# A change to a kernel

A Trainium2 kernel in Tile. Each change is traced through the code before it is run; then its result is given, and at the end why.

## The inputs

From the reference program:

~~~python
D_MODEL = 2048
BATCH = 1
SEQ = 256
DEPTH = 1
CHUNK = 64
Q_BLOCK = 128
ATT_HEADS = 4
ATT_HEAD_DIM = 128
ATT_V_DIM = 2 * ATT_HEAD_DIM
ATT_WIDTH = ATT_HEADS * ATT_V_DIM
ROPE_THETA = 10000.0
CONV_CH = D_MODEL - ATT_WIDTH
CONV_WIDTH = 31
QK_COLS = ATT_HEADS * 2 * ATT_HEAD_DIM
IN_COLS = 2 * QK_COLS + ATT_WIDTH + 2 * CONV_CH
MIX_WIDTH = ATT_WIDTH + CONV_CH
FFN_HIDDEN = int(math.ceil(8 * D_MODEL / 3 / 256) * 256)
EPS = 1e-6
LN_EPS = 1e-5
kernel_name = "hybrid_diffattn_conformerconv_block"
_drawn_inputs = setup_inputs
def setup_inputs(seed: int = 0) -> dict:
    key = jax.random.key(seed)
    ks = jax.random.split(key, 20)
    f32 = jnp.float32
    L = DEPTH
    d = ATT_HEAD_DIM
    nrm = lambda k, shape, s: jax.random.normal(k, shape, f32) * s
    return {
        "x": jax.random.normal(ks[0], (BATCH, SEQ, D_MODEL), f32),
        "norm1_g": 1.0 + nrm(ks[1], (L, D_MODEL), 0.02),
        "w_in": nrm(ks[2], (L, D_MODEL, IN_COLS), D_MODEL ** -0.5),
        "q_norm_g": 1.0 + nrm(ks[3], (L, d), 0.02),
        "k_norm_g": 1.0 + nrm(ks[4], (L, d), 0.02),
        "lambda_q1": nrm(ks[5], (L, d), 0.1),
        "lambda_k1": nrm(ks[6], (L, d), 0.1),
        "lambda_q2": nrm(ks[7], (L, d), 0.1),
        "lambda_k2": nrm(ks[8], (L, d), 0.1),
        "subln_g": 1.0 + nrm(ks[9], (L, ATT_V_DIM), 0.02),
        "conv_w": nrm(ks[10], (L, CONV_WIDTH, 1, CONV_CH), CONV_WIDTH ** -0.5),
        "conv_b": nrm(ks[11], (L, CONV_CH), 0.02),
        "conv_ln_g": 1.0 + nrm(ks[12], (L, CONV_CH), 0.02),
        "conv_ln_b": nrm(ks[13], (L, CONV_CH), 0.02),
        "w_out": nrm(ks[14], (L, MIX_WIDTH, D_MODEL), MIX_WIDTH ** -0.5),
        "norm2_g": 1.0 + nrm(ks[15], (L, D_MODEL), 0.02),
        "w_gate": nrm(ks[16], (L, D_MODEL, FFN_HIDDEN), D_MODEL ** -0.5),
        "w_up": nrm(ks[17], (L, D_MODEL, FFN_HIDDEN), D_MODEL ** -0.5),
        "w_down": nrm(ks[18], (L, FFN_HIDDEN, D_MODEL), FFN_HIDDEN ** -0.5),
    }
def setup_inputs(seed=0):
    import zlib
    import numpy as np
    out = dict(_drawn_inputs(seed))
    spreads = {}
    factors = {'norm1_g': 2.857,
     'q_norm_g': 5.88,
     'k_norm_g': 5.66,
     'lambda_k2': 3.823,
     'subln_g': 5.333,
     'conv_b': 3.369,
     'conv_ln_g': 6.362,
     'conv_ln_b': 7.004,
     'norm2_g': 4.373}
    for name, (base, spread) in spreads.items():
        noise = np.random.default_rng([zlib.crc32(name.encode()), seed]).standard_normal(out[name].shape)
        drawn = base * np.exp(spread * noise) if base else spread * noise
        out[name] = __import__('jax').numpy.asarray(drawn.astype(out[name].dtype))
    for name, factor in factors.items():
        out[name] = (out[name] * factor).astype(out[name].dtype)
    return out
~~~

## The kernel

This version passes the check below. Parts that the changes do not touch are left out, as marked.

~~~python
import math
from collections import deque
from contextlib import ExitStack
import numpy as np
import concourse.bass as bass
import concourse.tile as tile
from concourse import mybir
from concourse.masks import make_identity
from concourse._compat import with_exitstack
F32 = mybir.dt.float32
F32R = mybir.dt.float32r
AF = mybir.ActivationFunctionType
ALU = mybir.AluOpType
AX = mybir.AxisListType
P = 128
D = 2048
S = 256
NM = S // P
CHUNK = 64
H = 4
DH = 128
E = 2 * DH
CC = 1024
NCT = CC // P
W = 31
FF = 5632
KD = D // P
N = 512
LINE = 128
EPS = 1e-6
LN_EPS = 1e-5
LAMBDA_INIT = 0.8 - 0.6 * math.exp(0.0)
THETA = 10000.0
MASKED = -3.0e38
ROWS = (("norm1_g", "g1", KD), ("norm2_g", "g2", KD), ("subln_g", "sg", 2),
        ("conv_b", "cb", NCT), ("conv_ln_g", "lg", NCT), ("conv_ln_b", "lb", NCT))
VECS = ("q_norm_g", "k_norm_g", "lambda_q1", "lambda_k1", "lambda_q2", "lambda_k2")
NR = sum(n for _, _, n in ROWS)
AT = {key: sum(n for _, _, n in ROWS[:i]) for i, (_, key, _) in enumerate(ROWS)}
NK = 2
WARM = 17
XLOADS = {0: range(0, 1), 1: range(1, 4), 3: range(4, 8), 5: range(8, 12), 7: range(12, 16)}
XSQUARES = 4
XWHOLE = 40
FIRST_CUTS = (1, 1)
OPENING = KD // NK + 1
CONV_TILES = 2
AHEAD = 2
RAW_BUFS = 5
AUX = 4
LAG = (3, 2, 6)
HL_BUFS = 3
KTILE_US = 1.30
TAP_US = 0.396
CHAIN_US = 0.127
LO_US = 0.568
FGROUPS = (4, 4, 3)
HK = KD // 2
NS = 4
REST = [k for k in range(KD) if k % HK >= NS]
TWOS = [tuple(REST[i : i + 2]) for i in range(0, len(REST), 2)]
BY_DMA = dict(g=TWOS[:2], u=TWOS[1::2])
ORDER = "sggsggsuusuu"
FIRST_ORDER = "gsggsgsuusuu"
HD = N // P
NDS = (4, 4, 2)
DORDERS = {4: (ORDER, ORDER), 3: ("gguusggsuu", "gggsgsuuuu")}
DOWN_BY_DMA = {4: (dict(g=(1,), u=(1, 3)), dict(g=(0, 1), u=(1, 3))), 3: (dict(g=(), u=()),) * 2}
Q1, Q6, Q7, Q5, Q2, Q4, Q3, QX = range(8)
PRODUCTS = ((Q6, 5, 1), (Q7, 6, 2), (Q5, 4, 3), (Q4, 3, 0), (Q1, 0, 5), (Q2, 1, 6), (Q3, 2, 4))
SUMMED = 4
HI_AHEAD, LO_AHEAD = 3, 2
PAIR_AHEAD = 6
FIRSTS = [sum(FGROUPS[: g + 1]) for g in range(len(FGROUPS))]
def rope_constants():
    inv = np.float32(THETA) ** (-np.arange(0, DH, 2, dtype=np.float32) / np.float32(DH))
    ang = np.arange(S, dtype=np.float32)[:, None] * inv[None, :].astype(np.float32)
    c, s = np.cos(ang), np.sin(ang)
    return np.ascontiguousarray(
        np.stack([np.concatenate([c, c], -1), np.concatenate([-s, s], -1)], 1).astype(np.float32)
    )
def w_in_columns():
    q, k, v, a, g = (np.arange(1024) + 1024 * i for i in range(5))
    c = CONV_TILES * P
    conv = [part[i : i + c] for i in range(0, CC, c) for part in (g, a)]
    return np.concatenate([*conv, k[:N], q[:N], k[N:], q[N:], v])
# ... lines 87 to 91 left out
):
    nc = tc.nc
    PSUM = bass.MemoryType.PSUM
    act, dve, pool, pe, sp = nc.scalar, nc.vector, nc.gpsimd, nc.tensor, nc.sync
    const = ctx.enter_context(tc.tile_pool(name="const", bufs=1))
    lhs = ctx.enter_context(tc.tile_pool(name="lhs", bufs=KD // 2))
    wp = ctx.enter_context(tc.tile_pool(name="wp", bufs=4))
    early = ctx.enter_context(tc.tile_pool(name="early", bufs=2))
    prestack = ExitStack()
    pre = prestack.enter_context(tc.tile_pool(name="pre", bufs=2))
    small = prestack.enter_context(tc.tile_pool(name="small", bufs=4))
    acc_ps = ctx.enter_context(tc.tile_pool(name="acc", bufs=4, space=PSUM))
    aux_ps = ctx.enter_context(tc.tile_pool(name="aux", bufs=AUX, space=PSUM))
    h = [pre.tile([P, D], F32, tag=f"h{m}", name=f"h{m}", bufs=1) for m in range(NM)]
    away = ctx.enter_context(tc.tile_pool(name="away", bufs=1, space=bass.MemoryType.DRAM))
    hd = [away.tile([P, D], F32, tag=f"hd{m}", name=f"hd{m}") for m in range(NM)]
    ident = const.tile([P, P], F32, tag="ident", name="ident")
    make_identity(nc, ident)
    neghalf = const.tile([P, 8], F32, tag="neghalf", name="neghalf")
    pool.memset(neghalf, -0.5)
    def warm_up(n):
        warm = aux_ps.tile([P, N], F32, tag="aux", name="ps_warm")
        for _ in range(n):
            pe.transpose(warm[:, :P], ident, ident)
    warm_up(WARM)
    cols = const.tile([P, NR], F32, tag="cols", name="cols")
    act.dma_start(out=cols, in_=gains)
    act.copy(small.tile([P, 8], F32, tag="rsq", name="first"), neghalf)
    def col(key, k):
        return cols[:, AT[key] + k : AT[key] + k + 1]
    cw = pre.tile([P, LINE * 2], F32, tag="cw", name="cw", bufs=1)[:, : NCT * W].rearrange("p (c w) -> p c w", c=NCT)
    gcs = {}
    neg_lam = const.tile([P, 1], F32, tag="neg_lam", name="neg_lam")
    rt = pre.tile([P, NM, 2, DH], F32, tag="vb", name="rt")
    gb = pre.tile([P, 2, DH], F32, tag="att", name="gb", bufs=4)
    lamv = pre.tile([P, 4, DH], F32, tag="vc", name="lamv")
    def late_loads():
        sp.dma_start(out=cw.rearrange("p c w -> p (c w)"), in_=conv_w)
        for t, v in ((gb, vecs[:2]), (lamv, vecs[2:])):
            sp.dma_start(out=t, in_=v.rearrange("(o v) d -> o v d", o=1).to_broadcast(list(t.shape)))
        sp.dma_start(out=rt, in_=rope.rearrange("(m p) c d -> p m c d", p=P))
    def late_constants():
        late_loads()
        while not normed:
            yield
        yield from lag(16)
        act.mul(cols[:, AT["sg"] : AT["sg"] + 2], cols[:, AT["sg"] : AT["sg"] + 2], 1.0 - LAMBDA_INIT)
        act.mul(gb[:, 0, :], gb[:, 0, :], 1.0 / math.sqrt(DH))
        hd = DH // 2
        for i, key in enumerate("qk"):
            for m in range(NM):
                t = pre.tile([P, 2, DH], F32, tag=f"gcs{key}{m}", name=f"gcs{key}{m}", bufs=1)
                pool.tensor_tensor(t[:, 0, :], rt[:, m, 0, :], gb[:, i, :], ALU.mult)
                pool.tensor_tensor(t[:, 1, :hd], rt[:, m, 1, :hd], gb[:, i, hd:], ALU.mult)
                pool.tensor_tensor(t[:, 1, hd:], rt[:, m, 1, hd:], gb[:, i, :hd], ALU.mult)
                gcs[key, m] = t
        lp = pre.tile([P, 2, DH], F32, tag="att", name="lp", bufs=4)
        for i in range(2):
            pool.tensor_tensor(lp[:, i, :], lamv[:, 2 * i, :], lamv[:, 2 * i + 1, :], ALU.mult)
        yield from lag(4)
        dve.tensor_reduce(ls, lp, AX.X, ALU.add)
    ls = const.tile([P, 2], F32, tag="ls", name="ls")
    def negative_lambda():
        le = const.tile([P, 2], F32, tag="le", name="le")
        act.activation(le, ls, AF.Exp)
        pool.tensor_tensor(neg_lam, le[:, 1:2], le[:, 0:1], ALU.subtract)
        pool.tensor_scalar(neg_lam, neg_lam, 1.0, -LAMBDA_INIT, ALU.mult, ALU.add)
    def rsqrt_mean(dst, ss, n, eps):
        k = dst.shape[-1]
        t = small.tile([P, 8], F32, tag="rsq", name="rsq")
        pool.tensor_scalar(t[:, :k], ss, 1.0 / n, eps, ALU.mult, ALU.add)
        pool.tensor_tensor(dst, t[:, :k], neghalf[:, :k], ALU.pow)
    halves = {}
    def lhs_pair(pfx, k):
        if k % 2 == 0:
            halves[pfx] = lhs_two(pfx, k)
        return tuple(t[:, k % 2, :] for t in halves[pfx])
    def lhs_two(pfx, k):
        return tuple(lhs.tile([P, 2, S], F32R, tag=f"l{x}", name=f"{pfx}{x}{k}") for x in ("hi", "lo"))
    def split_scaled(pair, src, scale):
        hi, lo = pair
        act.activation(hi, src, AF.Copy, scale=scale)
        dve.scalar_tensor_tensor(lo, src, scale, hi.bitcast(F32), ALU.mult, ALU.subtract)
    running = []
    def start(gen):
        running.append(gen)
    def resume():
        chunks_done[0] += 1
        for g in list(running):
            if next(g, StopIteration) is StopIteration:
                running.remove(g)
    def lag(n):
        for _ in range(n):
            yield
    held = [0]
    def room(n, hold=0):
        while held[0] + n > AUX:
            yield
        held[0] += hold
    side = []
    credit = [0.0]
    turn = [0]
    def spend(us):
        credit[0] -= us
    def run_side():
        credit[0] = min(credit[0] + KTILE_US, KTILE_US)
        while side and credit[0] > 0:
            side_step()
    def side_step():
        two = side[:2]
        turn[0] += 1
        q = two[turn[0] % len(two)]
        spend(TAP_US if len(two) > 1 else TAP_US + CHAIN_US)
        q.popleft()()
        if not q:
            side.remove(q)
    chunks = []
    before = {}
    def block(w, cols, ks, xs, done=None, bkey=None, first=True, last=True, spare=False, cuts=()):
        ks = list(ks)
        cols = [(cols, N)] if isinstance(cols, int) else cols
# ... lines 213 to 224 left out
    def load_chunk(c):
        view = lambda t: t.rearrange("p (k n) -> p k n", n=c["width"])[:, : c["nk"]]
        c["view"] = view
        if c.get("spare_raw"):
            c["raw"] = view(early.tile([P, 4 * N], F32, tag="wb", name="raw")[:, : NK * N])
        else:
            c["raw"] = view(wp.tile([P, NK * N], F32, tag="raw", name="raw", bufs=RAW_BUFS))
        o = 0
        rows = c["w"].rearrange("(k p) n -> p k n", p=P)
        for col, n in c["cols"]:
            sp.dma_start(out=c["raw"][:, :, o : o + n], in_=rows[:, c["rows"], col : col + n])
            o += n
    def round_chunk(c):
        c["hi"] = c["view"](wp.tile([P, NK * N], F32R, tag="whi", name="whi", bufs=HL_BUFS))
        act.copy(c["hi"], c["raw"])
        if c["by_dma"]:
            c["lo"] = c["view"](wp.tile([P, NK * N], F32R, tag="wlo", name="wlo", bufs=HL_BUFS))
            act.activation(c["lo"], c["raw"], AF.Copy, scale=-1.0)
            pool.dma_start(out=c["lo"], in_=c["raw"].bitcast(F32R), accum_op=ALU.add)
    def split_chunk(c):
        if not c["by_dma"]:
            c["lo"] = c["view"](wp.tile([P, NK * N], F32R, tag="wlo", name="wlo", bufs=HL_BUFS))
            dve.tensor_tensor(c["lo"], c["raw"], c["hi"].bitcast(F32), ALU.subtract)
            spend(LO_US * c["nk"] * c["width"] / N)
    def operand(xs, k):
        while (pair := xs(k)) is None:
            while side:
                side_step()
            resume()
        return pair
    accs = {}
    def multiply(c):
        hi, lo = c["hi"], c["lo"]
        key = c["bkey"]
        if c["first"]:
            if c["spare"]:
# ... lines 261 to 263 left out
                accs[key] = [aux_ps.tile([P, N], F32, tag="aux", name="acc") for _ in range(NM)]
            else:
                accs[key] = [acc_ps.tile([P, N], F32, tag="acc", name="acc") for _ in range(NM)]
# ... lines 267 to 269 left out
        def first_half(m, j):
            ms = slice(m * P, (m + 1) * P)
            xhi, xlo = operand(c["xs"], c["k0"] + j)
            pe.matmul(ps[m], xhi[:, ms], hi[:, j, :], start=c["first"] and j == 0, stop=False)
            pe.matmul(ps[m], xlo[:, ms], hi[:, j, :], start=False, stop=False)
        def second_half(m, j):
            ms = slice(m * P, (m + 1) * P)
            xhi, _ = operand(c["xs"], c["k0"] + j)
            pe.matmul(ps[m], xhi[:, ms], lo[:, j, :], start=False, stop=c["last"] and j == nk - 1)
# ... lines 279 to 329 left out
    rstd1 = [const.tile([P, 1], F32, tag=f"rstd1_{m}", name=f"rstd1_{m}") for m in range(NM)]
    def square_sum(src, accum, **kw):
        junk = pre.tile([P, N], F32, tag="junk", name="junk", bufs=1)
        act.activation(junk[:, : src.shape[-1]], src, AF.Square, accum_out=accum, **kw)
    qkT = {key: pre.tile([P, 2 * H, S], F32, tag=f"{key}T", name=f"{key}T", bufs=1) for key in "qk"}
    def x_load(ks):
        half = qkT["qk"[ks[0] // 8]]
        sp.dma_start(out=half[:, ks[0] % 8 : ks[-1] % 8 + 1, :], in_=xt[:, ks[0] : ks[-1] + 1, :])
    def x_split(ks):
        for k in ks:
            xT[k] = lhs_pair("x", k)
            split_scaled(xT[k], qkT["qk"[k // 8]][:, k % 8, :], col("g1", k))
    def x_square(n):
        part = lambda i: qkT["qk"[i // 2]][:, i % 2 * XSQUARES : (i % 2 + 1) * XSQUARES, :]
        act.activation(part(n), part(n), AF.Square)
        if n:
            dve.tensor_tensor(part(0), part(0), part(n), ALU.add)
    def x_norm():
# ... lines 348 to 357 left out
        ps = aux_ps.tile([P, N], F32, tag="aux", name="ps_n")
# ... lines 359 to 361 left out
        ss = small.tile([P, NM], F32, tag="ss1", name="ss1")
# ... lines 363 to 369 left out
    NB = N // P
    HN = N // 2
    UP = NB * (S + W - 1)
    upad = [pre.tile([P, -(-UP // LINE) * LINE], F32, tag=f"upad{b}", name=f"upad{b}", bufs=1)[:, :UP].rearrange(
# ... lines 374 to 376 left out
    y = pre.tile([P, NCT, S], F32, tag="y", name="y", bufs=1)
    def glu_done(c0, nct, ps):
# ... lines 379 to 383 left out
        for m in range(NM):
            sig.append(pre.tile([P, HN], F32, tag="p1", name="sig"))
            act.activation(sig[m][:, :w], ps[m][:, :w], AF.Sigmoid, scale=rstd1[m])
        yield from lag(2 if c0 else 1)
        us = []
        for m in range(NM):
            u = pre.tile([P, HN], F32, tag="wt", name="u", bufs=4)
# ... lines 391 to 395 left out
        pt = aux_ps.tile([P, 2, S], F32, tag="aux", name="ps_u")
# ... lines 397 to 406 left out
    def tap(k, ct):
        src = upad[ct // NB][:, ct % NB, k : k + S]
        wk = cw[:, ct, k : k + 1]
        dve.scalar_tensor_tensor(y[:, ct, :], src, wk, y[:, ct, :], ALU.mult, ALU.add)
        if k == W - 1:
            tapped[ct // NB] += 1
            if tapped[ct // NB] == NB:
                start(conv_back(ct // NB))
    tapped = [0, 0]
    ytok = {}
    stats = [small.tile([P, 2, dve.BN_STATS_DIM], F32, tag=f"stats{m}", name=f"stats{m}", bufs=1) for m in range(NM)]
    mixc = {}
    mixa = {}
    def conv_back(b):
# ... lines 421 to 423 left out
        for m in range(NM):
            pt = aux_ps.tile([P, N], F32, tag="aux", name="ps_y")
# ... lines 426 to 441 left out
        act.activation(small.tile([P, 8], F32, tag="rsq", name="first"), neghalf, AF.Silu)
        mv = small.tile([P, NM, 2], F32, tag="mv", name="mv")
        for m in range(NM):
            dve.bn_aggr(mv[:, m, :], stats[m].rearrange("p a b -> p (a b)"))
        lnr = small.tile([P, NM], F32, tag="lnr", name="lnr")
        rsqrt_mean(lnr, mv[:, :, 1], 1.0, LN_EPS)
        lnb = small.tile([P, NM], F32, tag="lnb", name="lnb")
# ... lines 449 to 455 left out
        for b in range(2):
            for t in range(NB // 2):
                yield from room(1)
                pt = aux_ps.tile([P, 2, S], F32, tag="aux", name="ps_ln")
# ... lines 460 to 463 left out
                for j in range(2):
                    ct = b * NB + 2 * t + j
                    z = pre.tile([P, S], F32, tag="p1", name="z")
                    act.activation(z, pt[:, j, :], AF.Silu, bias=col("lb", ct), scale=col("lg", ct))
                    hi = pre.tile([P, S], F32R, tag="mchi", name=f"mchi{ct}", bufs=NCT)
                    lo = pre.tile([P, S], F32R, tag="mclo", name=f"mclo{ct}", bufs=NCT)
# ... lines 470 to 474 left out
    v_sb = [pre.tile([P, H * E], F32, tag=f"v{m}", name=f"v{m}", bufs=1) for m in range(NM)]
# ... lines 476 to 489 left out
    def qk_rows(key, b, m, ps):
        G = N // DH
        spend(1.65)
        ss = small.tile([P, G], F32, tag="ssq", name="ssq")
        for j in range(G):
            square_sum(ps[:, j * DH : (j + 1) * DH], ss[:, j : j + 1], scale=rstd1[m])
        f = small.tile([P, G], F32, tag="fq", name="fq")
# ... lines 497 to 499 left out
        qn = pre.tile([P, G, DH], F32, tag="va", name="qn")
# ... lines 501 to 503 left out
        t1 = pre.tile([P, G, DH], F32, tag="vb", name="t1")
        t2 = pre.tile([P, G, DH], F32, tag="vc", name="t2")
        tab = gcs[key, m]
        hd = DH // 2
# ... lines 508 to 514 left out
        pt = aux_ps.tile([P, G, P], F32, tag="aux", name="ps_qk")
# ... lines 516 to 520 left out
    def attend_scores(hd):
# ... lines 522 to 524 left out
        for m in range(NM):
            L = (m + 1) * P
            sc = aux_ps.tile([P, 2, S], F32, tag="aux", name="ps_s")
# ... lines 528 to 534 left out
        for m in range(NM):
            L = (m + 1) * P
            sc = scs[m]
            dve.memset(sc[:CHUNK, :, L - CHUNK : L], MASKED)
            nmx = small.tile([P, 2], F32, tag="nmx", name="nmx")
# ... lines 540 to 543 left out
        for m in range(NM):
            L = (m + 1) * P
            pr = pre.tile([P, 2, S], F32, tag="pr", name="pr", bufs=4)
            sm = small.tile([P, 2], F32, tag="sm", name="sm")
            for c in range(2):
                act.activation(pr[:, c, :L], scs[m][:, c, :L], AF.Exp, bias=nmxs[m][:, c : c + 1],
                               accum_out=sm[:, c : c + 1])
            prs.append(pr)
            sms.append(sm)
        held[0] -= 2
        yield from lag(2)
        rs, a1s = [], []
        for m in range(NM):
            r = small.tile([P, 2], F32, tag="r", name="r")
            dve.reciprocal(r, sms[m])
            a1 = small.tile([P, 1], F32, tag="a1", name="a1")
            pool.tensor_tensor(a1, r[:, 1:2], neg_lam, ALU.mult)
            rs.append(r)
            a1s.append(a1)
        spend(0.3)
        yield from lag(2)
        p1s = []
        for m in range(NM):
            L = (m + 1) * P
            p1 = pre.tile([P, S], F32, tag="p1", name="p1")
            act.activation(p1[:, :L], prs[m][:, 1, :L], AF.Copy, scale=a1s[m])
            p1s.append(p1)
        yield from lag(2)
        wts = []
        for m in range(NM):
            L = (m + 1) * P
            wt = pre.tile([P, S], F32, tag="wt", name="wt", bufs=4)
            dve.scalar_tensor_tensor(wt[:, :L], prs[m][:, 0, :L], rs[m][:, 0:1], p1s[m][:, :L], ALU.mult, ALU.add)
            wts.append(wt)
        spend(0.4)
        yield from lag(4)
        yield from room(1)
        pt = aux_ps.tile([P, 3, P], F32, tag="aux", name="ps_wt")
        pe.transpose(pt[:, 0, :], wts[0][:, :P], ident)
        pe.transpose(pt[:, 1, :], wts[1][:, :P], ident)
        pe.transpose(pt[:, 2, :], wts[1][:, P:], ident)
        wT = qkT["q"][:, 2 * hd : 2 * hd + 2, :].rearrange("p g s -> p (g s)")[:, : 3 * P].rearrange("p (k s) -> p k s", k=3)
        act.copy(wT, pt)
        wTs[hd] = wT
    def v_done(b, ps):
        yield
        for m in range(NM):
            act.activation(v_sb[m][:, b * N : (b + 1) * N], ps[m], AF.Copy, scale=rstd1[m])
        yield
        for hd in (2 * b, 2 * b + 1):
            start(attend_values(hd))
            yield
    def attend_values(hd):
        while hd not in wTs:
            yield
        wT = wTs.pop(hd)
        atts = []
        yield from room(1, 1)
        o = aux_ps.tile([P, NM, E], F32, tag="aux", name="ps_o")
        for m in range(NM):
            for k in range(m + 1):
                pe.matmul(o[:, m, :], wT[:, (0 if m == 0 else 1 + k), :], v_sb[k][:, hd * E : (hd + 1) * E],
                          start=k == 0, stop=k == m)
        yield
        ss = small.tile([P, NM], F32, tag="sso", name="sso")
        for m in range(NM):
            square_sum(o[:, m, :], ss[:, m : m + 1])
        r = small.tile([P, NM], F32, tag="ro", name="ro")
        rsqrt_mean(r, ss, E, EPS)
        yield from lag(2)
        for m in range(NM):
            at_ = pre.tile([P, E], F32, tag="att", name="att", bufs=4)
            act.activation(at_, o[:, m, :], AF.Copy, scale=r[:, m : m + 1])
            atts.append(at_)
        held[0] -= 1
        yield
        yield from room(1)
        pt = aux_ps.tile([P, 2, S], F32, tag="aux", name="ps_at")
        for e in range(2):
            for m in range(NM):
                pe.transpose(pt[:, e, m * P : (m + 1) * P], atts[m][:, e * P : (e + 1) * P], ident)
        for e in range(2):
            mixa[2 * hd + e] = lhs_pair("a", 2 * hd + e) if hd >= 2 else tuple(
                pre.tile([P, S], F32R, tag=t, name=t, bufs=4) for t in ("mahi", "malo"))
            split_scaled(mixa[2 * hd + e], pt[:, e, :], col("sg", e))
        spend(-0.9)
    hT = {}
    hn = []
    ss2 = [const.tile([P, 4], F32, tag=f"ss2_{m}", name=f"ss2_{m}") for m in range(NM)]
    rstd2 = [const.tile([P, 1], F32, tag=f"rstd2_{m}", name=f"rstd2_{m}") for m in range(NM)]
    def out_done(n, ps):
        cs = slice(n * N, (n + 1) * N)
        for m in range(NM):
            dve.tensor_tensor(h[m][:, cs], h[m][:, cs], ps[m], ALU.add)
        if n == 2:
            held[0] -= NM
        yield
        for t in range(0, N // P, 2):
            k = n * (N // P) + t
            yield from room(1)
            pt = aux_ps.tile([P, 2, S], F32, tag="aux", name="ps_h")
            for i in range(2):
                for m in range(NM):
                    pe.transpose(pt[:, i, m * P : (m + 1) * P], h[m][:, (k + i) * P : (k + i + 1) * P], ident)
            if k % HK == 0:
                hn.append(early.tile([P, HK, S], F32, tag="wb", name="hn"))
            rows = hn[k // HK][:, k % HK : k % HK + 2, :]
            for i in range(2):
                act.activation(rows[:, i, :], pt[:, i, :], AF.Copy, scale=col("g2", k + i))
            hi, lo = lhs_two("h", k)
            act.copy(hi, rows)
            dve.tensor_tensor(lo, rows, hi.bitcast(F32), ALU.subtract)
            for i in range(2):
                hT[k + i] = (hi[:, i, :], lo[:, i, :])
            yield
        for m in range(NM):
            square_sum(h[m][:, cs], ss2[m][:, n : n + 1])
            pool.dma_start(out=hd[m][:, cs], in_=h[m][:, cs])
        if n == D // N - 1:
            yield
            for m in range(NM):
                ss = small.tile([P, 1], F32, tag="ssh", name="ssh")
                dve.tensor_reduce(ss, ss2[m], AX.X, ALU.add)
                rsqrt_mean(rstd2[m], ss, D, EPS)
            yield
            yield
            prestack.close()
            ffn["pool"] = ctx.enter_context(tc.tile_pool(name="ffn", bufs=1))
            start(make_forms())
    ffn = {}
    actT = {}
    sil = {}
    def silu_done(ps):
        yield
        for m in range(NM):
            sil[m] = ffn["pool"].tile([P, N], F32, tag=f"sum{m}", name="sil")
            act.activation(sil[m], ps[m], AF.Silu, scale=rstd2[m])
    def up_done(j, ps):
        fp = ffn["pool"]
        aa = []
        for m in range(NM):
            a = fp.tile([P, N], F32, tag=f"sum{2 + m}", name="a")
            dve.scalar_tensor_tensor(a, ps[m], rstd2[m], sil[m], ALU.mult, ALU.mult)
            aa.append(a)
        yield from lag(4)
        yield from transposed(j, aa)
    def transposed(j, aa):
        last = j + 1 in FIRSTS and NDS[group_of(j)[0]] < HD
        b = j - group_of(j)[1]
        for t in range(N // P // 2):
            pool_, tag = (acc_ps, "acc") if last else (aux_ps, "aux")
            pt = pool_.tile([P, 2, S], F32, tag=tag, name="ps_a")
            for i in range(2):
                for m in range(NM):
                    c = (2 * t + i) * P
                    pe.transpose(pt[:, i, m * P : (m + 1) * P], aa[m][:, c : c + P], ident)
            g = group_of(j)[0]
            nd = NDS[g]
            if b < 2 and 2 * t < nd:
                if not b and not t:
                    raw_act[g] = ffn["pool"].tile([P, 2, nd, S], F32, tag="draw", name="raw_act")
                act.copy(raw_act[g][:, b, 2 * t : 2 * t + 2, :], pt)
                yield from lag(3 if last else 6)
                if b and 2 * t + 2 == nd:
                    start(make_down_forms(g))
                continue
            hi, lo = lhs_two("a", j * (N // P) + 2 * t)
            act.copy(hi, pt)
            yield from lag(1 if last else 2)
            dve.tensor_tensor(lo, pt, hi.bitcast(F32), ALU.subtract)
            for i in range(2):
                actT[j * (N // P) + 2 * t + i] = (hi[:, i, :], lo[:, i, :])
            yield from lag(1 if last else 4)
    def group_of(j):
        j0 = 0
        for g, nb in enumerate(FGROUPS):
            if j < j0 + nb:
                return g, j0
            j0 += nb
    raw_act = {}
    down_forms = {}
    def make_down_forms(g):
        nd = NDS[g]
        gap = lambda: lag(5 if FGROUPS[g] == 4 else 2)
        raw = raw_act.pop(g)
        a11, a21 = (raw[:, 0, :, m * P : (m + 1) * P] for m in range(NM))
        a12, a22 = (raw[:, 1, :, m * P : (m + 1) * P] for m in range(NM))
        one = lambda tag, dt, name: lhs.tile([P, 4, P], dt, tag=tag, name=name)[:, :nd]
        hi = [one("lhi", F32R, "dhi") for _ in range(4)]
        lo = [one("llo", F32R, "dlo") for _ in range(4)]
        f4, f5, f6, f2 = (one(t, F32, "dsums") for t in ("lhi", "lhi", "llo", "llo"))
        act.copy(hi[0], a11)
        dve.scalar_tensor_tensor(f4, a21, -1.0, a22, ALU.mult, ALU.subtract)
        yield from gap()
        act.copy(hi[1], a12)
        dve.scalar_tensor_tensor(f5, f4, -1.0, a11, ALU.mult, ALU.subtract)
        yield from gap()
        act.activation(hi[2], a22, AF.Copy, scale=-1.0)
        dve.tensor_tensor(f6, a11, a21, ALU.subtract)
        yield from gap()
        hs = ffn["pool"].tile([P, 2, nd, P], F32R, tag="dhs", name="dhs")
        for i, f in ((0, f4), (1, f5)):
            act.copy(hs[:, i], f)
        dve.tensor_tensor(f2, a12, f5, ALU.subtract)
        yield from gap()
        act.copy(hi[3], f2)
        for i, a in ((0, a11), (1, a12)):
            dve.tensor_tensor(lo[i], a, hi[i].bitcast(F32), ALU.subtract)
            yield from gap()
        dve.scalar_tensor_tensor(lo[2], a22, -1.0, hi[2].bitcast(F32), ALU.mult, ALU.subtract)
        yield from gap()
        dve.tensor_tensor(lo[3], f2, hi[3].bitcast(F32), ALU.subtract)
        yield from gap()
        ls = ffn["pool"].tile([P, 4, nd, P], F32R, tag="draw", name="dls")
        act.copy(ls[:, 3], f6)
        for i, (f, h) in enumerate(((f4, hs[:, 0]), (f5, hs[:, 1]), (f6, ls[:, 3]))):
            dve.tensor_tensor(ls[:, i], f, h.bitcast(F32), ALU.subtract)
            if i:
                yield from gap()
        down_forms[g] = {f: (hi[i], lo[i]) for i, f in enumerate((0, 1, 3, 2))}
        down_forms[g].update({4: (hs[:, 0], ls[:, 0]), 5: (hs[:, 1], ls[:, 1]), 6: (ls[:, 3], ls[:, 2])})
    forms = {}
    def make_forms():
        fp = ffn["pool"]
        rep = fp.tile([P, S], F32, tag="sum1", name="rep")
        for m in range(NM):
            act.activation(rep[:, m * P : (m + 1) * P], ident, AF.Identity, bias=rstd2[m], scale=0.0)
        yield
        ps = aux_ps.tile([P, N], F32, tag="aux", name="ps_r")
# ... lines 773 to 775 left out
        rb = fp.tile([P, S], F32, tag="sum2", name="rb")
        act.copy(rb, ps[:, :S])
        yield
        for i in range(2):
# ... lines 780 to 784 left out
        chi = fp.tile([P, 2 * nr, S], F32R, tag="chi", name="chi")
        clo = fp.tile([P, 2 * nr, S], F32R, tag="clo", name="clo")
        for i in range(2):
            act.copy(chi[:, i * nr : (i + 1) * nr], hn[i][:, NS:])
        yield
        for i in range(2):
            dve.tensor_tensor(clo[:, i * nr : (i + 1) * nr], hn[i][:, NS:],
                              chi[:, i * nr : (i + 1) * nr].bitcast(F32), ALU.subtract)
            yield
        forms.update(plain={k: (chi[:, i, :], clo[:, i, :]) for i, k in enumerate(REST)})
        a11, a21 = (hn[0][:, :NS, m * P : (m + 1) * P] for m in range(NM))
        a12, a22 = (hn[1][:, :NS, m * P : (m + 1) * P] for m in range(NM))
        fhi = fp.tile([P, 7, NS, P], F32R, tag="fhi", name="fhi")
        flo = fp.tile([P, 7, NS, P], F32R, tag="flo", name="flo")
        f = fp.tile([P, 7, NS, P], F32, tag="wh", name="sums", bufs=2)
        dve.scalar_tensor_tensor(f[:, 4], a21, -1.0, a22, ALU.mult, ALU.subtract)
        dve.scalar_tensor_tensor(f[:, 5], f[:, 4], -1.0, a11, ALU.mult, ALU.subtract)
        act.copy(fhi[:, 0], a11)
        act.copy(fhi[:, 1], a12)
        act.activation(fhi[:, 3], a22, AF.Copy, scale=-1.0)
        yield
        dve.tensor_tensor(f[:, 6], a11, a21, ALU.subtract)
        dve.tensor_tensor(f[:, 2], a12, f[:, 5], ALU.subtract)
        act.copy(fhi[:, 4:7], f[:, 4:7])
        act.copy(fhi[:, 2], f[:, 2])
        yield
        for i, a in ((0, a11), (1, a12)):
            dve.tensor_tensor(flo[:, i], a, fhi[:, i].bitcast(F32), ALU.subtract)
        yield
        dve.scalar_tensor_tensor(flo[:, 3], a22, -1.0, fhi[:, 3].bitcast(F32), ALU.mult, ALU.subtract)
        dve.tensor_tensor(flo[:, 2], f[:, 2], fhi[:, 2].bitcast(F32), ALU.subtract)
        yield
        dve.tensor_tensor(flo[:, 4:7], f[:, 4:7], fhi[:, 4:7].bitcast(F32), ALU.subtract)
        forms.update(pair={f: (fhi[:, f], flo[:, f]) for f in range(7)})
    def load_pair(c):
        c["b"] = early.tile([P, 4, N], F32, tag="wb", name="wb")
        for i, kind in enumerate("ug"):
            w, col = c["from"][kind]
            sp.dma_start(out=c["b"][:, 2 * i : 2 * i + 2, :],
                         in_=w.rearrange("(k p) n -> p k n", p=P)[:, c["rows"], col : col + N])
    def round_pair(c):
        fp = ffn["pool"]
        assert "pair" in forms
        b = c["b"]
        c["t"] = t = fp.tile([P, 4, N], F32, tag="wt", name="wt")
        c["hi"] = fp.tile([P, 7, N], F32R, tag="wh", name="wh", bufs=2)
        dve.tensor_tensor(t[:, 2:4], b[:, 1:3], b[:, 0:1].to_broadcast([P, 2, N]), ALU.subtract)
        dve.tensor_tensor(t[:, 1], b[:, 1], t[:, 3], ALU.add)
        dve.tensor_tensor(t[:, 0], t[:, 1], b[:, 3], ALU.subtract)
        act.copy(c["hi"][:, SUMMED:], b[:, 1:])
    def split_pair(c):
        act.copy(c["hi"][:, :SUMMED], c["t"])
        lob = ffn["pool"].tile([P, 7 - SUMMED, N], F32R, tag="wlb", name="wlb", bufs=2)
        lot = ffn["pool"].tile([P, SUMMED, N], F32R, tag="wlt", name="wlt", bufs=2)
        dve.tensor_tensor(lob, c["b"][:, 1:], c["hi"][:, SUMMED:].bitcast(F32), ALU.subtract)
        dve.tensor_tensor(lot, c["t"], c["hi"][:, :SUMMED].bitcast(F32), ALU.subtract)
        c["lo"] = [lot[:, i] for i in range(SUMMED)] + [lob[:, i] for i in range(7 - SUMMED)]
    def sum_bank(c, i):
        sums = c["sums"]
        if i not in sums:
            tag, pool_ = ("acc", acc_ps) if i < 4 else ("aux", aux_ps)
            sums[i] = pool_.tile([P, N], F32, tag=tag, name=f"q{i}")
        return sums[i]
    def multiply_pair(c):
        while (fs := c["pairs"]()) is None:
            resume()
        for n, (q, f, w) in enumerate(PRODUCTS):
            hi, lo = (x[:, c["p"], :] for x in fs[f])
            ps = sum_bank(c, q)
            first, last = c["first"].get(q), c["last"].get(q)
            pe.matmul(ps, hi, c["hi"][:, w], start=bool(first), stop=False)
            pe.matmul(ps, lo, c["hi"][:, w], start=False, stop=False)
            pe.matmul(ps, hi, c["lo"][w], start=False, stop=bool(last))
            if n in (1, 3, 5):
                resume()
# ... lines 860 to 862 left out
    def multiply_two(c):
        hi, lo = c["hi"], c["lo"]
        qs = (Q3, QX) if c["kind"] == "u" else (Q2, Q4)
        xs = []
        for k in c["ks"]:
            while (x := c["plain"](k)) is None:
                resume()
            xs.append(x)
        def first_half(m):
            ms = slice(m * P, (m + 1) * P)
            ps = sum_bank(c, qs[m])
            pe.matmul(ps, xs[i][0][:, ms], hi[:, i, :], start=i == 0 and bool(c["first"].get(qs[m])), stop=False)
            pe.matmul(ps, xs[i][1][:, ms], hi[:, i, :], start=False, stop=False)
        def second_half(m):
            ms = slice(m * P, (m + 1) * P)
            for i in range(2):
                pe.matmul(sum_bank(c, qs[m]), xs[i][0][:, ms], lo[:, i, :], start=False,
                          stop=i == 1 and bool(c["last"].get(qs[m])))
        if c is chunks[-1]:
            for m in range(NM):
# ... lines 883 to 893 left out
        if c["done"]:
            start(c["done"](c["sums"]))
    def fast_block(order, pairs, twos, sources, operands, half, whole, by_dma=dict(g=(), u=())):
        units, sums = [], {}
        left = dict(s=list(pairs), g=list(twos), u=list(twos))
        for kind in order:
            what = left[kind].pop(0)
            c = dict(kind=kind, sums=sums, done=None, first={}, last={}, rows=what["rows"], **operands)
            if kind == "s":
                c.update(p=what["p"], load=lambda c: None, round=round_pair, split=split_pair, multiply=multiply_pair,
                         uses=[q for q, _, _ in PRODUCTS])
                c["from"] = sources
            else:
                w, col = sources[kind]
                c.update(ks=what["ks"], w=w, nk=2, width=N, cols=[(col, N)], by_dma=what["k"] in by_dma[kind],
                         load=load_chunk, round=round_chunk, split=split_chunk, multiply=multiply_two,
                         uses=(Q3, QX) if kind == "u" else (Q2, Q4))
            units.append(c)
        assert not any(left.values())
        for q in range(8):
            users = [c for c in units if q in c["uses"]]
            users[0]["first"][q] = users[-1]["last"][q] = True
        [c for c in units if c["kind"] != "u"][-1]["done"] = half
        units[-1].update(done=whole, prompt=True)
        chunks.extend(units)
    def gate_up_block(j):
        fast_block(ORDER if j > 1 else FIRST_ORDER, [dict(p=p, rows=slice(p, p + HK + 1, HK)) for p in range(NS)],
                   [dict(ks=ks, rows=slice(ks[0], ks[1] + 1, ks[1] - ks[0]), k=ks) for ks in TWOS],
                   dict(g=(w_gate, j * N), u=(w_up, j * N)),
                   dict(pairs=lambda: forms.get("pair"), plain=lambda k: forms["plain"][k]),
                   products_done, lambda sums: block_done(j, sums),
                   BY_DMA if j > 1 and j not in FIRSTS else dict(g=(), u=BY_DMA["u"]))
    def down_pass(g, j0, nb):
        k0 = j0 * HD
        nd = NDS[g]
        ks = [k for k in range(nb * HD) if k >= 2 * HD or k % HD >= nd]
        twos = [dict(ks=(k0 + a, k0 + b), rows=slice(k0 + a, k0 + b + 1, b - a), k=i)
                for i, (a, b) in enumerate(zip(ks[::2], ks[1::2]))]
        for i, order in enumerate(DORDERS[nb]):
            n = 2 * i
            end = {}
            fast_block(order, [dict(p=p, rows=slice(k0 + p, k0 + p + HD + 1, HD)) for p in range(nd)], twos,
                       dict(g=(w_down, n * N), u=(w_down, (n + 1) * N)),
                       dict(pairs=lambda: down_forms.get(g), plain=actT.get),
                       lambda sums, n=n, end=end: down_half(g, n, sums, end),
                       lambda sums, n=n, end=end: down_whole(g, n, sums, end), DOWN_BY_DMA[nb][i])
    halfway = {}
    def bank_sums(q):
        w1, u2, u3, w4 = (ffn["pool"].tile([P, N], F32, tag=f"sum{i}", name=f"sum{i}") for i in range(4))
        act.copy(w1, q[Q1])
        yield
        dve.tensor_tensor(u2, q[Q6], w1, ALU.add)
        dve.tensor_tensor(u3, q[Q7], u2, ALU.add)
        dve.tensor_tensor(w4, q[Q5], u3, ALU.add)
        dve.tensor_tensor(u2, q[Q5], u2, ALU.add)
        dve.tensor_tensor(w1, q[Q2], w1, ALU.add)
        dve.tensor_tensor(u3, q[Q4], u3, ALU.add)
        return (w1, u3), (u2, w4)
    def products_done(q):
        g, u = yield from bank_sums(q)
        for t in g:
            act.activation(t, t, AF.Silu)
        halfway.update(g=g, u=u)
    def block_done(j, q):
        while "g" not in halfway:
            yield
        g, u = halfway.pop("g"), halfway.pop("u")
        for m, i in enumerate((Q3, QX)):
            dve.tensor_tensor(u[m], q[i], u[m], ALU.add)
        for m in range(NM):
            dve.tensor_tensor(u[m], u[m], g[m], ALU.mult)
        yield from lag(4)
        yield from transposed(j, u)
    hend = []
    def at_end(g, n):
        return g == len(FGROUPS) - 1 and n + 2 == D // N
    def fetch_end():
        t = ffn["pool"].tile([P, 7, NS, P], F32, tag="fhi", name="hend")
        t = t.rearrange("p a b c -> p (a b c)")
        for m in range(NM):
            hend.append(t[:, m * 2 * N : (m + 1) * 2 * N])
            sp.dma_start(out=hend[m], in_=hd[m][:, D - 2 * N :])
    def down_half(g, n, q, end):
        gs, us = yield from bank_sums(q)
        for m in range(NM):
            cs = slice(n * N, (n + 1) * N)
            if not at_end(g, n):
                pool.dma_start(out=hd[m][:, cs], in_=gs[m], accum_op=ALU.add)
            else:
                dve.tensor_tensor(hend[m][:, :N], hend[m][:, :N], gs[m], ALU.add)
                pool.dma_start(out=out[m * P : (m + 1) * P, cs], in_=hend[m][:, :N])
        yield
        if at_end(g, n):
            for m in range(NM):
                dve.tensor_tensor(hend[m][:, N:], hend[m][:, N:], us[m], ALU.add)
        end.update(us=us)
    def down_whole(g, n, q, end):
        while "us" not in end:
            yield
        us = end["us"]
        for m, i in enumerate((Q3, QX)):
            if not at_end(g, n):
                dve.tensor_tensor(us[m], q[i], us[m], ALU.add)
                pool.dma_start(out=hd[m][:, (n + 1) * N : (n + 2) * N], in_=us[m], accum_op=ALU.add)
                continue
            w = N // 2
            for a in range(0, N, w):
                hs = hend[m][:, N + a : N + a + w]
                dve.tensor_tensor(hs, hs, q[i][:, a : a + w], ALU.add)
                sp.dma_start(out=out[m * P : (m + 1) * P, (n + 1) * N + a : (n + 1) * N + a + w], in_=hs)
        if g == len(FGROUPS) - 1 and not at_end(g, n):
            fetch_end()
            yield from lag(6)
            for m in range(NM):
                cs = slice(n * N, (n + 2) * N)
                pool.dma_start(out=out[m * P : (m + 1) * P, cs], in_=hd[m][:, cs])
    fx, fh = xT.get, hT.get
    fm = lambda k: mixa.get(k) if k < 8 else mixc.get(k - 8)
    done = [lambda ps, c0=c0: glu_done(c0, CONV_TILES, ps) for c0 in range(0, NCT, CONV_TILES)]
    for b in range(2):
        done += [lambda ps, key=key, b=b: qk_done(key, b, ps) for key in "kq"]
    done += [lambda ps, b=b: v_done(b, ps) for b in range(2)]
    for i, d in enumerate(done):
        block(w_in, i * N, range(KD), fx, d, cuts=() if i else FIRST_CUTS)
    for ks, first, last in ((range(0, 4), True, False), (range(4, 8), False, False), (range(8, 16), False, True)):
        for n in range(3):
            block(w_out, n * N, ks, fm, (lambda ps, n=n: out_done(n, ps)) if last else None,
                  bkey=("o", n), first=first, last=last, spare=n == 2)
    block(w_out, 3 * N, range(16), fm, lambda ps: out_done(3, ps))
    for i, c in enumerate(chunks[OPENING:-12]):
        c["spare_raw"] = i % 3 == 2
    j0 = 0
    for g, nb in enumerate(FGROUPS):
        for j in range(j0, j0 + nb):
            if j:
# ... lines 1029 to 1037 left out
    def opening(i):
        def begin():
            if i in XLOADS:
                x_load(XLOADS[i])
            x_split(chunks[i]["ks"])
            if not i:
                start(x_norm())
        return begin
    def x_whole():
        for m in range(NM):
            sp.dma_start(out=h[m], in_=x[m * P : (m + 1) * P, :])
    for i in range(OPENING):
        before[i] = opening(i)
    before[OPENING] = lambda: start(late_constants())
    before[XWHOLE] = x_whole
    run_chunks()
_FLAT = {"x": (S, D), "xt": None, "w_in": (D, 5120), "conv_w": (W, CC), "w_out": (D, D), "w_gate": (D, FF),
         "w_up": (D, FF), "w_down": (FF, D)}
def kernel(**inputs):
# ... lines 1057 to 1059 left out
    arrays, args = {}, []
    given = {name: shape and np.asarray(inputs[name]).reshape(shape) for name, shape in _FLAT.items()}
    given["xt"] = given["x"].reshape(S, KD, P).transpose(2, 1, 0)
    given["w_in"] = given["w_in"][:, w_in_columns()]
# ... lines 1064 to 1067 left out
    for name, a in given.items():
        a = np.ascontiguousarray(a)
        arrays[f"in_{name}_dram"] = a
        args.append(nc.dram_tensor(f"in_{name}_dram", a.shape, mybir.dt.from_np(a.dtype), kind="ExternalInput").ap())
    args.append(nc.dram_tensor("out_0_dram", (S, D), F32, kind="ExternalOutput").ap())
# ... lines 1073 to 1077 left out
~~~

## The check

Each version is built for the chip and then run in the instruction-level simulator with its race detector on. The run must end, and the outputs must be finite and agree with the reference within bounds. A version can fail by a data race, a semaphore race, a deadlock, NaN or inf, wrong values, a read of memory that it has not written, or a refusal by the build. The simulator fills memory that was never written with NaN and refuses most reads of bytes that still belong to an earlier tile. Tile gives a tile its slot at its first write; tiles of one tag take their slots in the order in which the code first writes them, while other ready work may be reordered; a deadlock over slots is found when the kernel is built.

## Change 1, to the kernel above

~~~diff
--- before.py
+++ after.py
@@ -63,9 +63,10 @@
 ORDER = "sggsggsuusuu"
 FIRST_ORDER = "gsggsgsuusuu"
 HD = N // P
-NDS = (4, 4, 2)
-DORDERS = {4: (ORDER, ORDER), 3: ("gguusggsuu", "gggsgsuuuu")}
-DOWN_BY_DMA = {4: (dict(g=(1,), u=(1, 3)), dict(g=(0, 1), u=(1, 3))), 3: (dict(g=(), u=()),) * 2}
+NDS = (3, 3, 2)
+DORDERS = {4: ("gguusggsugsuu", "sggsuggsguuuu"), 3: ("gguusggsuu", "gggsgsuuuu")}
+DOWN_BY_DMA = {4: (dict(g=(), u=(2, 4)), dict(g=(2,), u=(2,))), 3: (dict(g=(), u=()),) * 2}
+HD_LAG = 3
 Q1, Q6, Q7, Q5, Q2, Q4, Q3, QX = range(8)
 PRODUCTS = ((Q6, 5, 1), (Q7, 6, 2), (Q5, 4, 3), (Q4, 3, 0), (Q1, 0, 5), (Q2, 1, 6), (Q3, 2, 4))
 SUMMED = 4
@@ -688,7 +689,7 @@
         yield from lag(4)
         yield from transposed(j, aa)
     def transposed(j, aa):
-        last = j + 1 in FIRSTS and NDS[group_of(j)[0]] < HD
+        last = j + 1 in FIRSTS
         b = j - group_of(j)[1]
         for t in range(N // P // 2):
             pool_, tag = (acc_ps, "acc") if last else (aux_ps, "aux")
@@ -702,9 +703,19 @@
             if b < 2 and 2 * t < nd:
                 if not b and not t:
                     raw_act[g] = ffn["pool"].tile([P, 2, nd, S], F32, tag="draw", name="raw_act")
-                act.copy(raw_act[g][:, b, 2 * t : 2 * t + 2, :], pt)
+                n = min(2, nd - 2 * t)
+                act.copy(raw_act[g][:, b, 2 * t : 2 * t + n, :], pt[:, :n])
+                if n == 1:
+                    k = j * (N // P) + 2 * t + 1
+                    if not b:
+                        odd[g] = lhs_two("a", k)
+                    hi, lo = (x[:, b, :] for x in odd[g])
+                    act.copy(hi, pt[:, 1])
+                    yield from lag(2)
+                    dve.tensor_tensor(lo, pt[:, 1], hi.bitcast(F32), ALU.subtract)
+                    actT[k] = hi, lo
                 yield from lag(3 if last else 6)
-                if b and 2 * t + 2 == nd:
+                if b and 2 * t + n == nd:
                     start(make_down_forms(g))
                 continue
             hi, lo = lhs_two("a", j * (N // P) + 2 * t)
@@ -720,7 +731,7 @@
             if j < j0 + nb:
                 return g, j0
             j0 += nb
-    raw_act = {}
+    raw_act, odd = {}, {}
     down_forms = {}
     def make_down_forms(g):
         nd = NDS[g]
@@ -729,8 +740,8 @@
         a11, a21 = (raw[:, 0, :, m * P : (m + 1) * P] for m in range(NM))
         a12, a22 = (raw[:, 1, :, m * P : (m + 1) * P] for m in range(NM))
         one = lambda tag, dt, name: lhs.tile([P, 4, P], dt, tag=tag, name=name)[:, :nd]
-        hi = [one("lhi", F32R, "dhi") for _ in range(4)]
-        lo = [one("llo", F32R, "dlo") for _ in range(4)]
+        hi = [one("lhi", F32R, "dhi") for _ in range(3)]
+        lo = [one("llo", F32R, "dlo") for _ in range(3)]
         f4, f5, f6, f2 = (one(t, F32, "dsums") for t in ("lhi", "lhi", "llo", "llo"))
         act.copy(hi[0], a11)
         dve.scalar_tensor_tensor(f4, a21, -1.0, a22, ALU.mult, ALU.subtract)
@@ -741,7 +752,9 @@
         act.activation(hi[2], a22, AF.Copy, scale=-1.0)
         dve.tensor_tensor(f6, a11, a21, ALU.subtract)
         yield from gap()
-        hs = ffn["pool"].tile([P, 2, nd, P], F32R, tag="dhs", name="dhs")
+        hs = ffn["pool"].tile([P, 4, nd, P], F32R, tag="dhs", name="dhs")
+        hi.append(hs[:, 2])
+        lo.append(hs[:, 3])
         for i, f in ((0, f4), (1, f5)):
             act.copy(hs[:, i], f)
         dve.tensor_tensor(f2, a12, f5, ALU.subtract)
@@ -975,6 +988,9 @@
             sp.dma_start(out=hend[m], in_=hd[m][:, D - 2 * N :])
     def down_half(g, n, q, end):
         gs, us = yield from bank_sums(q)
+        if not at_end(g, n):
+            end.update(us=us)
+            yield from lag(HD_LAG)
         for m in range(NM):
             cs = slice(n * N, (n + 1) * N)
             if not at_end(g, n):
@@ -994,13 +1010,17 @@
         for m, i in enumerate((Q3, QX)):
             if not at_end(g, n):
                 dve.tensor_tensor(us[m], q[i], us[m], ALU.add)
-                pool.dma_start(out=hd[m][:, (n + 1) * N : (n + 2) * N], in_=us[m], accum_op=ALU.add)
                 continue
             w = N // 2
             for a in range(0, N, w):
                 hs = hend[m][:, N + a : N + a + w]
                 dve.tensor_tensor(hs, hs, q[i][:, a : a + w], ALU.add)
                 sp.dma_start(out=out[m * P : (m + 1) * P, (n + 1) * N + a : (n + 1) * N + a + w], in_=hs)
+        if not at_end(g, n):
+            if FGROUPS[g] > 3:
+                yield from lag(HD_LAG)
+            for m in range(NM):
+                pool.dma_start(out=hd[m][:, (n + 1) * N : (n + 2) * N], in_=us[m], accum_op=ALU.add)
         if g == len(FGROUPS) - 1 and not at_end(g, n):
             fetch_end()
             yield from lag(6)
~~~

### Trace

1. The hunks, in order.
 - Constants: `NDS` goes from (4, 4, 2) to (3, 3, 2). `DORDERS[4]` gets two 13-unit strings, `DOWN_BY_DMA[4]` new indices, and `HD_LAG = 3` is new.
 - `transposed`, `last`: true for j = 3, 7, 10, so `pt` of blocks 3 and 7 moves from tag "aux" to "acc" with shorter lags.
 - `transposed`, raw branch: copies n columns. A leftover column goes to an `odd[g]` pair from tags "lhi"/"llo".
 - `odd` is created beside `raw_act`.
 - `make_down_forms`: three hi and three lo tiles from `lhs`. "dhs" grows to [P, 4, nd, P] and holds the fourth hi and lo.
 - `down_half`: publishes `us` early, then lags before the `gs` DMA to `hd`.
 - `down_whole`: the `us` DMAs move below the loop, after a lag for four-block groups.

2. Do the order strings match the lists? For nb = 4, nd = 3, `ks` keeps k >= 8 or k % 4 >= 3: 3, 7, 8 to 15, ten entries. That makes five twos: (3,7), (8,9), (10,11), (12,13), (14,15). "gguusggsugsuu" has s 3, g 5, u 5; "sggsuggsguuuu" has s 3, g 5, u 5. `assert not any(left.values())` holds and no pop meets an empty list. For nb = 3, nd = 2, there are eight entries, four twos and two pairs, as before. The indices 2 and 4 in `DOWN_BY_DMA` lie in 0..4.

3. Rows. Two (3,7) gives `slice(k0+3, k0+8, 4)`, rows 3 and 7. Pair p gives `slice(k0+p, k0+p+5, 4)`, rows p and p+4 for p = 0, 1, 2. Every one of the sixteen k is used exactly once.

4. Start and stop flags with "gguus...". `users[0]["first"][q]` puts the start for Q2 and Q4 on the first g, for Q3 and QX on the first u, and for Q1, Q6, Q7, Q5 on the first s. In `multiply_two` the start is set only at i == 0 of that unit, so each bank has one start and no later start clears its bits. The half callback sits on the last non-u unit: s at index 10 in the first string, g at index 8 in the second. By then every write to the six banks that `bank_sums` reads has been issued.

5. The raw branch by hand, group 0. Block b = 0, t = 0: n = 2, columns 0:2. At t = 1: n = min(2, 1) = 1, column 2:3 from `pt[:, :1]`, shapes [P, 1, S] on both sides. Then k = 0*4 + 3 = 3, and `odd[0]` is made with slice b = 0. Block b = 1, t = 1: k = 7 takes slice b = 1 of the same tile. Both slices of hi are written by `act.copy(hi, pt[:, 1])` and both of lo by the subtract, before `actT[k]` is published. At b = 1, 2t + n = 3 == nd starts the forms, with all of raw_act [P, 2, 3, S] written. For group 2, nd = 2: t = 0 has n = 2 and 2 == nd; t = 1 goes to the ordinary path. No column is left unwritten or unpublished.

6. Operand legality there: ScalarE and VectorE read an fp32 PSUM tile and write SBUF. The subtract has one PSUM and one SBUF input, so the Trainium skill's PSUM page limit of one PSUM tensor input for VectorE is kept.

7. `make_down_forms`: are `hi[3]` and `lo[3]` there before use? `hi.append(hs[:, 2])` and `lo.append(hs[:, 3])` come right after `hs`, ahead of `act.copy(hi[3], f2)` and the subtract into `lo[3]`. Slices 0 and 1 hold f4 and f5 as before, so nothing overlaps. `down_forms` maps forms 0, 1, 3, 2 to hi[0..3]; form 2 is f2, which is right.

8. Space: "draw" was 2*4*256*4 = 8192 bytes and is now 2*3*256*4 = 6144; `dls` needs 4*3*128*4 = 6144. "dhs" goes from 2*4*128*4 = 4096 to 4*3*128*4 = 6144. The sum stays 12288. The `lhs` tiles keep their size.

9. Slots of "lhi" (8). Before, a group first wrote 6 in forms (four hi, f4, f5) and 4 in blocks 2 and 3, ten in all. Now it is 1 odd, 5 forms and 4, again ten. f4 and f5 die at the end of the forms, whose remaining work needs no tile of blocks 2 and 3. "llo" has the same counts. `odd` dies after the two (3,7) units of the second pass; the next group's `odd` is first written after that group's own first block, so no circle is seen. The order of the blocks and down passes lies in left-out lines.

10. Does "acc" for blocks 3 and 7 make a circle? An s unit takes all four acc banks until the half callback, which needs k = 12 to 15 from `pt`. If `pt` came after the first s, that would lock. Under the string "gguus", four two-units come first, and they use only aux: Q2, Q4, Q3, QX. This explains leaving aux. `block_done` sets its first lag step on its first turn and reaches `pt` t = 0 on turn 5; lag(1) twice puts `pt` t = 1 on turn 7. Four units must give about seven resumes. The resume calls of `multiply_two` and `run_chunks` are left out. Group 2 in the passing code has the same "gguus" opening, the same `last` lags and the same dependence of later g units on its last block. That makes this a risk, not a fault shown by printed lines.

11. The `down_half` lag: `gs` tiles (sum0, sum2) are read by DMA three turns later. The next `bank_sums` comes a half pass later, at index 8 of the second string at the earliest, so the reads are issued well before the tags are rewritten. The early `end.update(us=us)` publishes tiles whose writes have already been traced in `bank_sums`. The repeat later stores the same object.

12. `down_whole`: `us` is final after the add, and each DMA follows it. Order on hd: in group 2, n = 0, the `gs` DMA to columns 0:N is traced after one yield in `bank_sums` and three of lag. `down_half` starts two units before `down_whole`, which then lags six turns before reading `hd[m][:, 0:2N]`. So the accumulate is traced before the read and Tile orders them. The `us` DMA has no lag there, since `FGROUPS[2]` is 3. `fetch_end` reads columns 1024 to 2047, last accumulated by group 1, n = 2; the lag of 3 there ends long before three more blocks do. Different groups accumulate into the same bytes, but Tile tracks these tiles.

13. Loads: `spare_raw` falls on `i % 3 == 2`, and 13-unit passes shift which chunks share "wb" (two slots) with pair loads. The look-ahead of pairs lies in left-out `run_chunks`; the printed lines show no cycle.

14. Weighing: counts, rows, flags, shapes, space and DMA order all close. The riskiest new access is the first write of `pt` in "acc" before the first s of a down pass. It is closed as far as visible by the four aux-only units of "gguus" against the seven turns needed. The shared "wb" slots remain the second doubt. Should it fail, a slot deadlock would be the form; the forecast is that it passes.

Verdict before the run: it passes the check (chance of passing: 79 in 100).

### Result

The version passed the check. It also gave the right result on a Trainium2 chip.

## Why change 1 passed

A near version deadlocked:

~~~text
DeadlockException: Deadlock detected!
Tile ahi10_4537 (needed by I-4539, InstTensorCopy from kernel.py::722) is waiting for a slot of tag 'lhi' of pool 'lhs' (bufs=8); all of that tag's slots are held by ahi3_3852, ahi8_4464, dhi_4264, dhi_4265, dhi_4266, dhi_4267, dsums_4272, dsums_4273.
Tile wb_4696 (needed by I-4697, InstDMACopy from kernel.py::834) is waiting for a slot of tag 'wb' (without tag= or offset=, a tile's tag is its name) of pool 'early' (bufs=2); all of that tag's slots are held by wb_4418, wb_4511.
If the tiles on a line above must be live at the same time, raise bufs= for their tag or give some of them another tag.
[cut]
~~~

From that version to this one:

~~~diff
--- before.py
+++ after.py
@@ -741,6 +741,6 @@
         a12, a22 = (raw[:, 1, :, m * P : (m + 1) * P] for m in range(NM))
         one = lambda tag, dt, name: lhs.tile([P, 4, P], dt, tag=tag, name=name)[:, :nd]
-        hi = [one("lhi", F32R, "dhi") for _ in range(4)]
-        lo = [one("llo", F32R, "dlo") for _ in range(4)]
+        hi = [one("lhi", F32R, "dhi") for _ in range(3)]
+        lo = [one("llo", F32R, "dlo") for _ in range(3)]
         f4, f5, f6, f2 = (one(t, F32, "dsums") for t in ("lhi", "lhi", "llo", "llo"))
         act.copy(hi[0], a11)
@@ -753,5 +753,7 @@
         dve.tensor_tensor(f6, a11, a21, ALU.subtract)
         yield from gap()
-        hs = ffn["pool"].tile([P, 2, nd, P], F32R, tag="dhs", name="dhs")
+        hs = ffn["pool"].tile([P, 4, nd, P], F32R, tag="dhs", name="dhs")
+        hi.append(hs[:, 2])
+        lo.append(hs[:, 3])
         for i, f in ((0, f4), (1, f5)):
             act.copy(hs[:, i], f)
~~~

The tightest place is tag "lhi", which has `KD // 2` = 8 slots. With `nd` = 3 each four-block group adds one long-lived tile: `odd[g] = lhs_two("a", k)`. Its four block tiles and form tiles are needed together with it, because the first pass reads `actT` up to k = 14, 15 and both passes read them all. In this version that is 1 odd + 3 `dhi` + 4 block tiles = 8, once the two `dsums` are free. The fit is exact.

The near version kept `range(4)`: 1 + 4 + 4 = 9 tiles for 8 slots. Its message shows the tag full with `ahi3_3852`, four `dhi`, two `dsums` and `ahi8_4464`, while `ahi10_4537` waits. Even with both `dsums` released, one block tile would lack a slot. Why the `dsums` were still held is not shown; the wait on `wb_4696` is likely a consequence.

The lines that keep it right are `range(3)` with `hi.append(hs[:, 2])` and `lo.append(hs[:, 3])`, which put the fourth form in "dhs". That tile had to stay for forms 4 and 5 anyway. The kernel before the change had no odd tile: 4 + 4 = 8. The rule, that a first write needs a free slot of its tag, comes from the message; the count comes from the code.

The trace in hindsight. The deciding place is step 9. Its totals of ten recount correctly, and it says that f4, f5 die with the forms, so eight long-lived tiles remain for eight slots; it never writes that comparison. Step 14 named the `pt` tiles in "acc" as riskiest instead, though the near version stuck on "lhi". Step 11 is false in "at index 8 of the second string at the earliest": in group 2 the second string is "gggsgsuuuu", whose last unit other than u is index 5; the step's conclusion stands. Step 13 is false in that 13-unit passes shift which chunks get `spare_raw`: the printed loop over `chunks[OPENING:-12]` runs before the loop over `FGROUPS`, so it marks only chunks of `w_in` and `w_out`, and no printed line sets it on a down unit. Step 10 rested on left-out resume calls, step 13 on left-out `run_chunks`, and step 9 left the block order open. The pass settles these doubts for this build.

To carry over. When a change to block sizes adds a long-lived tile to a shared tag, count the tiles of that tag that must be live together against its slots, after subtracting scratch tiles that die early, not only the total of first writes.
